# A change to a kernel

A Trainium2 kernel in raw Bass. Each change is traced through the code before it is run; then its result is given, and at the end why.

## The inputs

From the reference program:

~~~python
D_MODEL = 1024
BATCH = 1
SEQ = 256
DEPTH = 4
CHUNK = 64
N_MIXERS = 3
HEAD_DIM = 64
N_HEADS = D_MODEL // HEAD_DIM
D_FF = -(-8 * D_MODEL // (3 * 256)) * 256
RMS_EPS = 1e-6
ROPE_THETA = 10000.0
RW_DECAY_LORA = max(32, int(round(1.8 * D_MODEL ** 0.5 / 32)) * 32)
RW_AAA_LORA = max(32, int(round(1.8 * D_MODEL ** 0.5 / 32)) * 32)
RW_MV_LORA = max(32, int(round(1.3 * D_MODEL ** 0.5 / 32)) * 32)
RW_GATE_LORA = max(32, int(round(0.6 * D_MODEL ** 0.8 / 32)) * 32)
RW_GN_EPS = HEAD_DIM * 1e-5
SB_QBLOCK = 128
DS_TOPK_MAX = 256
DS_IDX_HEADS = 8
DS_IDX_DIM = 64
DS_QBLOCK = CHUNK
DS_IN_WIDTH = 3 * D_MODEL + DS_IDX_HEADS * DS_IDX_DIM + DS_IDX_DIM + DS_IDX_HEADS
N_RWKV = (DEPTH + 2) // 3
N_SB = (DEPTH + 1) // 3
N_DSA = DEPTH // 3
DEPTH_2 = 2
GRID_W = 64
CTX_LEN = 256
EPS = 1e-6
N_MOD = 9
D_FF_2 = 2816
CONV_A_W = 256
CONV_A_K = 3
SGU_W = 256
SGU_GROUPS = 4
SGU_GROUP_W = SGU_W // SGU_GROUPS
CHUNK_2 = 128
DA_HEADS = 4
DA_HEAD_DIM = 64
CONF_W = 256
def setup_inputs(seed=0):
    out = dict(first_inputs(seed))
    for name, value in second_inputs(seed + 1).items():
        if name != "x":
            out[name + "_2"] = value
    return out
def setup_inputs(seed=0):
    import zlib
    import numpy as np
    out = dict(_drawn_inputs(seed))
    spreads = {}
    factors = {'norm_mix': 3.098,
     'norm_ffn': 3.861,
     'rw_w1': 8.0,
     'rw_w2': 8.0,
     'rw_a0': 3.478,
     'rw_v0': 8.0,
     'rw_v1': 3.573,
     'rw_v2': 3.525,
     'rw_k_k': 5.325,
     'rw_k_a': 3.224,
     'rw_ln_w': 7.197,
     'rw_ln_b': 7.513,
     'ds_q_norm': 8.0,
     'ds_k_norm': 8.0,
     'norm_g_2': 4.588,
     'sgu_b_2': 56.1,
     'lam_p_2': 3.077,
     'subln_g_2': 200.0,
     'conf_db_2': 64.0,
     'conf_ln_g_2': 200.0,
     'conf_ln_b_2': 200.0,
     'final_g_2': 23.686}
    for name, (base, spread) in spreads.items():
        noise = np.random.default_rng([zlib.crc32(name.encode()), seed]).standard_normal(out[name].shape)
        drawn = base * np.exp(spread * noise) if base else spread * noise
        out[name] = jnp.asarray(drawn.astype(out[name].dtype))
    for name, factor in factors.items():
        out[name] = (out[name] * factor).astype(out[name].dtype)
    return out
~~~

## The kernel

This version passes the check below. Parts that the changes do not touch are left out, as marked.

~~~python
from contextlib import ExitStack, contextmanager
import numpy as np
import concourse.bass as bass
import concourse.mybir as mybir
F32 = mybir.dt.float32
F32R = mybir.dt.float32r
ACT = mybir.ActivationFunctionType
ALU = mybir.AluOpType
AX_X = mybir.AxisListType.X
P = 128
S = 256
TT = S // P
D = 1024
C = D // P
H = 16
DH = 64
# ... lines 17 to 19 left out
CHUNK = 64
NCH = S // CHUNK
# ... lines 22 to 30 left out
RING = 4
KPAN = 8
D2 = 2
N_MOD = 9
# ... lines 35 to 49 left out
class Counts:
# ... lines 51 to 57 left out
    def after(self, eng, sem, n=1):
        have = self.at(eng, sem) + n
        self.start(eng, sem, have)
        if (sem, name_of(eng)) in self.turns:
            i, per = self.turns[sem, name_of(eng)]
            assert have > 0
            return i * per + have
        return have if have > 0 else None
    @contextmanager
    def repeat(self, eng, n, per):
        with eng.Fori(0, n) as i:
            at = {sem: self.at(eng, sem) for sem in per}
            for sem, k in per.items():
                self.turns[sem, name_of(eng)] = (i, k)
            yield i
        for sem, k in per.items():
            assert self.at(eng, sem) == at[sem] + k
            self.start(eng, sem, at[sem] + n * k)
            del self.turns[sem, name_of(eng)]
class Projection:
    def __init__(self, name, steps, panels, tokens_out=False, direct=False):
        self.name, self.steps, self.panels = name, steps, panels
        self.tokens_out = tokens_out
        self.width = S if tokens_out else P
        self.direct = direct
        self.pps = len(panels)
        self.tiles = TT if tokens_out else 1 + max(p[4] for p in panels)
        self.body = RING // self.tiles
        self.n_panels = steps * self.pps
        self.n_tiles = 0 if direct else steps * self.tiles
# ... lines 88 to 93 left out
def constants():
# ... lines 95 to 100 left out
    half = DH // 2
# ... lines 102 to 136 left out
    at, cols, n = {}, [], 0
    for name, a in parts.items():
        a = np.asarray(a, np.float32)
        at[name] = (n, a.shape[1])
# ... lines 141 to 144 left out
    rows, at, n = [], {}, 0
# ... lines 146 to 148 left out
        at[name] = n
# ... lines 150 to 153 left out
    rows, at, n = [], {}, 0
    for name, k in (("conv_a_w_2", CA_K * D2), ("conf_dw_2", CF_K * D2), ("conf_db_2", D2),
                    ("conf_ln_g_2", D2), ("conf_ln_b_2", D2)):
        at[name] = n
        rows.append((name, n, k))
        n += k
    return rows, at, n
# ... lines 161 to 166 stand in the diff
            off = place[0] if at is None else at
            t = nc.alloc_sbuf_tensor_at(name, [P, cols], dt, offset=off)
            if at is None:
                place[0] += -(-cols * 4 // 64) * 64
            return t
        def sem(name):
            return ctx.enter_context(nc.semaphore(name))
# ... lines 174 to 191 stand in the diff
        eps = sb("eps", 2)
        STD = sb("STD", S)
# ... lines 194 to 199 stand in the diff
            w_at.append(place[0])
            W.append(sb(f"W{i}", C * S))
        HH = sb("HH", FC * S, F32R, at=w_at[0])
# ... lines 203 to 209 stand in the diff
        lwa2 = sb("lwa2", D)
        lg2 = sb("lg2", D)
        lgv2 = sb("lgv2", D)
        BRH, BRL = sb("BRH", 10 * S, F32R, at=l_at), sb("BRL", 10 * S, F32R, at=l_at + 10 * S * 4)
        assert place[0] <= nc.sbuf_usable_end, (place[0], nc.sbuf_usable_end)
        bank = [ctx.enter_context(nc.psum_tensor(f"bank{i}", [P, 512], F32)) for i in range(8)]
# ... lines 216 to 222 stand in the diff
            return VEC_v[:, :, VAT[name] + row:VAT[name] + row + 1].to_broadcast([P, C, S])
        counts = Counts()
        after, repeat = counts.after, counts.repeat
        const_landed = sem("const_landed")
        rows_landed = sem("rows_landed")
# ... lines 228 to 233 stand in the diff
        bank_free = sem("bank_free")
        operand_ready = sem("operand_ready")
        consts_set = sem("consts_set")
        vec_turned = sem("vec_turned")
        vec_ready = sem("vec_ready")
        x_turned = sem("x_turned")
# ... lines 240 to 245 stand in the diff
        silu_ready = sem("silu_ready")
        hidden_ready = sem("hidden_ready")
        dve_step = sem("dve_step")
# ... lines 249 to 262 left out
        direct_used = sem("direct_used")
# ... lines 264 to 298 left out
        hi_part = sem("hi_part")
# ... lines 300 to 327 left out
        AH_v, AL_v = v3(AH, AW), v3(AL)
# ... lines 329 to 334 left out
        order = []
        def plan(g):
            g.p0 = sum(x.n_panels for x in order)
            g.t0 = sum(x.n_tiles for x in order)
            order.append(g)
            G[g.name] = g
# ... lines 341 to 354 stand in the diff
                    plan(dense(f"sb.{n}", a["sb_w_qkv"][0], j * D, D, A, tokens_out=n == "v"))
                plan(dense("sb.out", a["sb_w_out"][0], 0, D, OUT))
            else:
                plan(dense("ds.q", a["ds_w_in"][0], 0, D, A))
                plan(dense("ds.qi", a["ds_w_in"][0], 3 * D, IDX_H * DH, A))
                plan(dense("ds.k", a["ds_w_in"][0], D, D, A))
                plan(dense("ds.v", a["ds_w_in"][0], 2 * D, D, A, tokens_out=True))
# ... lines 362 to 389 left out
        NORM_AFTER = {n: (X, True) for n in ("ffn0.down", "ffn1.down", "ffn2.down", "f21x.down")}
        NORM_AFTER |= {n: (CTX, True) for n in ("f10c.down", "f11c.down")}
        NORM_AFTER |= {n: (X, False) for n in ("f20c.down", "mix1c.v")}
        SPLIT_AFTER = {"rw0.out": "ffn0", "sb.out": "ffn1", "ds.out": "ffn2", "rw3.out": "ffn3", "ffn3.down": "f10x",
                       "f10x.down": "f10c", "mix0c.o": "f20c", "mix0x.o": "f20x", "f20x.down": "f11x",
                       "f11x.down": "f11c", "mix1x.o": "f21x"}
        def steps_of(eng, g, per, step, peel=False, last_straight=False):
            full = g.steps // g.body
            first = 1 if peel or any(counts.at(eng, x) < 0 for x in per) else 0
            last = full - (1 if last_straight else 0)
            for s in range(first * g.body):
                step(s, s % g.body)
            if last - first > 1:
# ... lines 403 to 405 left out
                begin = last * g.body
            else:
                begin = first * g.body
            for s in range(begin, g.steps):
                step(s, s % g.body)
        def load_panel(sp, g, s, slot, k=0):
# ... lines 412 to 430 stand in the diff
            behind_direct = at > 0 and order[at - 1].direct
            def step(s, j):
# ... lines 433 to 439 stand in the diff
                            sp.wait_ge(lo_ready, n)
                    load_panel(sp, g, s, slot, k)
            steps_of(sp, g, {lo_ready: g.body * g.pps}, step, peel=behind_direct)
        def pool_panels(pool, name):
            g = G[name]
            def step(s, j):
                for k, (_, _, _, nk, _, _) in enumerate(g.panels):
# ... lines 447 to 449 left out
                    pool.tensor_tensor(wlo[slot][:, 0:n], raw[slot][:, 0:n], whi[slot][:, 0:n],
                                                   ALU.subtract).then_inc(lo_ready, 1)
            steps_of(pool, g, {hi_ready: g.body * g.pps}, step)
        def act_round(act, g, q):
            slot, n = (g.p0 + q) % RING, g.panels[q % g.pps][3] * g.width
            act.wait_ge(raw_landed[slot], after(act, raw_landed[slot], 16))
            act.activation(whi[slot][:, 0:n], raw[slot][:, 0:n], ACT.Copy).then_inc(hi_ready, 1)
        def act_panels(act, name, work=None, by_hand=False, then=None):
            g = G[name]
            x_next, own = NORM_AFTER.get(name, (None, False))
            split_for = SPLIT_AFTER.get(name)
            at = order.index(g)
            following = order[at + 1] if at + 1 < len(order) else None
            def step(s, j):
                for k in range(g.pps):
                    act.wait_ge(panels_done, after(act, panels_done))
                    if work:
                        work(s, j, k)
                    q = j * g.pps + k + RING
                    if isinstance(s, int) and s * g.pps + k + RING >= g.n_panels:
                        if following and not following.direct:
                            act_round(act, following, s * g.pps + k + RING - g.n_panels)
                    else:
                        act_round(act, g, q)
# ... lines 474 to 483 stand in the diff
                    act_squares(act, x_next, s if own else min(C, squared[0] + 2))
            if by_hand:
                return lambda s: step(s, s % g.body)
            n = g.body * g.pps
            per = {panels_done: n, **{r: 16 * n // RING for r in raw_landed}}
            if work:
                per |= work.per
            if then:
                per |= then.per
# ... lines 493 to 509 stand in the diff
            if f.shift is None:
                return
            m = f.shift.unsqueeze(2)
# ... lines 513 to 534 stand in the diff
            if not split_for:
                dve_tiles(dve, name, take_residual(dve, x, gate))
                return
            tile = dve_tiles(dve, name, take_residual(dve, x, gate), by_hand=True)
            own = FFN[split_for].after_own
            for s in range(g.steps):
# ... lines 541 to 550 stand in the diff
        def act_squares(act, x, until):
            for c in range(squared[0], until):
                o = slice(c * S, (c + 1) * S)
                act.activation(W[8][:, o], x[:, o], ACT.Square).then_inc(squares_ready, 1)
            squared[0] = max(squared[0], until)
        def pe_panels(pe, name, fills=1, by_hand=False, chunked=False, chunk_ready=operand_ready, after_first=None):
            g = G[name]
            known = [0]
            if not chunked:
                pe.wait_ge(operand_ready, after(pe, operand_ready, fills))
# ... lines 561 to 564 left out
            def tokens_step(s, j):
                for k, (_, _, k0, nk, _, (oh, ol)) in enumerate(g.panels):
                    slot = (g.p0 + j * g.pps + k) % RING
                    pe.wait_ge(lo_ready, after(pe, lo_ready))
                    for tt in range(TT):
                        if k == 0:
                            free_bank()
                        ps = bank[(g.t0 + j * g.tiles + tt) % RING][:, 0:g.width]
# ... lines 573 to 578 left out
                    mm.then_inc(panels_done, 1)
            def step(s, j):
# ... lines 581 to 583 left out
                for k, (_, _, k0, nk, tile, (oh, ol)) in enumerate(g.panels):
                    slot = (g.p0 + j * g.pps + k) % RING
                    ps = bank[(g.t0 + j * g.tiles + tile) % RING]
                    if tile not in started:
                        free_bank()
                    pe.wait_ge(lo_ready, after(pe, lo_ready))
# ... lines 590 to 599 left out
                    mm.then_inc(panels_done, 1)
# ... lines 601 to 606 left out
        def dve_tiles(dve, name, take, per=None, by_hand=False):
            g = G[name]
            def step(s, j):
                dve.wait_ge(panels_done, after(dve, panels_done, g.pps))
# ... lines 611 to 615 left out
        def take_copy(dve, dst, scale=None):
            def take(s, j, banks):
# ... lines 618 to 620 left out
                else:
                    dve.tensor_scalar(o, banks[0][:, 0:S], scale, None, ALU.mult).then_inc(bank_free, 1)
            return take
        def take_tokens(dve, dst):
            def take(s, j, banks):
                for tt in range(TT):
                    dve.tensor_copy(dst[:, tt, bass.ds(s * S, S)], banks[tt][:, 0:S]).then_inc(bank_free, 1)
            return take
        def take_residual(dve, x, gate=None):
            def take(s, j, banks):
                o = x[:, bass.ds(s * S, S)]
                if gate is None:
                    dve.tensor_tensor(o, o, banks[0][:, 0:S], ALU.add).then_inc(bank_free, 1)
                else:
                    dve.scalar_tensor_tensor(o, banks[0][:, 0:S], gate[:, bass.ds(s, 1)], o,
                                                          ALU.mult, ALU.add).then_inc(bank_free, 1)
            return take
        def split(dve, src, dst=None):
            hi, lo = dst or A
            n = src.shape[1] // S
            src = src[:, :].rearrange("p (c t) -> p c t", t=S)
            dve.tensor_copy(hi[:, 0:n], src).then_inc(dve_step, 1)
            dve.wait_ge(dve_step, after(dve, dve_step))
            dve.tensor_tensor(lo[:, 0:n], src, hi[:, 0:n], ALU.subtract).then_inc(operand_ready, 1)
            dve.wait_ge(operand_ready, after(dve, operand_ready))
        def act_norm(act, x, h=None, shift=None):
# ... lines 647 to 649 left out
            act.activation(STD[:, :], bank[4][:, 0:S], ACT.Sqrt, bias=eps[:, 0:1], scale=1.0 / D).then_inc(std_ready, 1)
            if h is None:
                return
            for c in range(C):
                o, i = AH_v[:, c, 0:S], h[:, c * S:(c + 1) * S]
                act.wait_ge(h_ready, after(act, h_ready))
                if shift:
                    act.activation(o, i, ACT.Identity, bias=shift(c)).then_inc(hi_part, 1)
                else:
                    act.activation(o, i, ACT.Copy).then_inc(hi_part, 1)
# ... lines 660 to 664 left out
        def dve_norm(dve, x, gain, h, shift=None, to_operand=True):
# ... lines 666 to 668 left out
            def rest(c):
                o = slice(c * S, (c + 1) * S)
                dve.wait_ge(h_ready, after(dve, h_ready))
                dve.wait_ge(hi_part, after(dve, hi_part))
# ... lines 673 to 676 left out
                op.then_inc(operand_ready, 1)
# ... lines 678 to 684 left out
            if to_operand:
                rest(C - 2)
                rest(C - 1)
                dve.wait_ge(operand_ready, after(dve, operand_ready, C))
# ... lines 689 to 693 left out
        FFN = {}
# ... lines 695 to 699 left out
        def act_ffn(act, name):
# ... lines 701 to 703 left out
            def gate(s, j, k):
                if k == 0 and isinstance(s, int) and s == 0:
                    act.wait_ge(sums_ready, after(act, sums_ready))
                    act.activation(STD[:, :], bank[4][:, 0:S], ACT.Sqrt, bias=eps[:, 0:1], scale=1.0 / D).then_inc(std_ready, 1)
# ... lines 708 to 714 left out
                    op.then_inc(silu_ready, 1)
            gate.per = {gate_ready: 2}
# ... lines 717 to 724 stand in the diff
        def pe_ffn_down(pe, name, by_hand=False):
            return pe_panels(pe, f"{name}.down", chunked=True, chunk_ready=hidden_ready, by_hand=by_hand)
        def dve_ffn(dve, name):
            f = FFN[name]
            dve_low_parts(dve, name, C)
            low_made[0] = 0
            dve.wait_ge(operand_ready, after(dve, operand_ready, C))
# ... lines 732 to 736 left out
            def step(s, j):
                banks = [bank[(g.t0 + j * g.tiles + t) % RING] for t in range(g.tiles)]
                b = j % 2
                dve.wait_ge(panels_done, after(dve, panels_done))
# ... lines 741 to 743 left out
                dve.wait_ge(panels_done, after(dve, panels_done))
# ... lines 745 to 758 left out
                dve.tensor_tensor(HL[:, o], hidden, HH[:, o], ALU.subtract).then_inc(hidden_ready, 1)
# ... lines 760 to 763 left out
        def pe_heads(pe, mat, src, chunks=C, first=4):
# ... lines 765 to 776 left out
        def act_inverse_root(act, t):
            act.activation(t, t, ACT.Ln).then_inc(act_step, 1)
            act.wait_ge(act_step, after(act, act_step))
            act.activation(t, t, ACT.Exp, scale=-0.5).then_inc(root_ready, 1)
        RW_H, RW_D, RW_XA, RW_XB, RW_R, RW_K, RW_A, RW_CUM, RW_G = W[0], W[1], W[2], CTX, W[3], W[4], W[6], W[7], W[8]
        RW_Q, RW_P, RW_B, RW_C, RW_Y, RW_BONUS = W[3], W[0], W[1], W[4], W[6], W[2]
        lora_wa, lora_g, lora_gv = silu[0], silu[1], hid
        WEND = sb("WEND", C * NCH)
# ... lines 785 to 791 stand in the diff
        INV_BANKS = [(bank[0], bank[1], bank[2]), (bank[3], bank[4], bank[6])]
# ... lines 793 to 801 stand in the diff
        def lora_parts(layer):
            parts = [("w", RW_XB, lw1, L_W), ("a", RW_XB, la1, L_A)]
# ... lines 804 to 849 left out
        def act_lora(act, part, j):
# ... lines 851 to 862 left out
            dst = {"w": RW_CUM, "a": RW_A, "v": RW_XA, "g": RW_G}[name]
# ... lines 864 to 872 left out
        def act_rwkv(act, layer):
# ... lines 874 to 886 left out
            act.activation(RW_CUM[:, :], RW_XB[:, :], ACT.Exp, scale=-DECAY).then_inc(exp_ready, 1)
            act.activation(RW_XB[:, :], RW_XB[:, :], ACT.Exp, scale=DECAY).then_inc(exp_ready, 1)
            act_ada_rows(act, bank[0], ADA_FIRST)
            act_ada_place(act, layer // 3, bank[0], 0, ADA_FIRST)
            for ch in range(NCH):
                for k, t in enumerate((VT, BT, CT)):
                    act.wait_ge(turned_ready, after(act, turned_ready))
                    act.activation(t, bank[5 + k % 2][:, :], ACT.Copy).then_inc(turned_taken, 1)
                act.wait_ge(rhs_ready, after(act, rhs_ready))
                act.activation(RHS, bank[3][:, :], ACT.Copy).then_inc(rhs_taken, 1)
                for lv in range(1, 6):
                    for h, banks in zip(HALF, INV_BANKS):
                        act.wait_ge(inv_half, after(act, inv_half))
                        act.activation(IT[:, h], banks[0][:, h], ACT.Copy).then_inc(inv_half_taken, 1)
                act_ada_rows(act, ADA_BANK, 4)
                for h, banks in zip(HALF, INV_BANKS):
                    act.wait_ge(sol_ready, after(act, sol_ready))
                    act.activation(SOL[:, h], banks[0][:, h], ACT.Copy, scale=-1.0).then_inc(sol_taken, 1)
                act_ada_place(act, layer // 3, ADA_BANK, ADA_FIRST + 4 * ch, 4)
            out_panels = G[f"rw{layer}.out"]
            for slot in range(RING):
                counts.start(act, raw_landed[slot], 16 * out_panels.p0 // RING)
                act_round(act, out_panels, slot)
# ... lines 910 to 922 stand in the diff
            for k in range(ADA_N // P):
                mm = pe.transpose(ps[:, k * P:k * P + n], ada_tok[0:n, k * P:(k + 1) * P], const("ident")[0:n, 0:n])
            mm.then_inc(ada_turned, 1)
        def act_ada_rows(act, ps, groups):
            act.wait_ge(direct_used, after(act, direct_used, RING * groups))
            act.activation(ada_tok[0:32 * groups, :], ps[0:32 * groups, :], ACT.Copy).then_inc(ada_rows, 1)
        def act_ada_place(act, l, ps, first, groups):
            act.wait_ge(ada_turned, after(act, ada_turned))
            k = ADA_N // P
            o = both[l][:, first * k * 2:(first + groups) * k * 2].rearrange("p (g k s) -> p g k s", k=k, s=2)
            for g in range(groups):
                op = act.activation(o[:, g], ps[:, :].rearrange("p (k m) -> p k m", k=k)[:, :, 32 * g:32 * g + 2], ACT.Copy)
            op.then_inc(ada_ready, 1)
        def pe_ada_start(pe, layer):
# ... lines 937 to 945 stand in the diff
            halves = [[(c, slice(DH * hh, DH * hh + DH)) for c in range(C // 2 * h, C // 2 * (h + 1)) for hh in range(2)]
                      for h in range(2)]
            heads = halves[0] + halves[1]
            visits = [0]
# ... lines 950 to 960 stand in the diff
            for ch in range(NCH):
                def tok(t, c, r):
                    return t[r, c * S + ch * CHUNK:c * S + (ch + 1) * CHUNK]
                def sq(t, c, r):
                    return t[r, c * DH:(c + 1) * DH]
                for k, (l, r_) in enumerate(((RW_B, RW_P), (RW_P, RW_B), (RW_C, RW_P), (RW_B, RW_Q), (RW_C, RW_Q))):
# ... lines 967 to 1044 left out
        def dve_scan(dve, layer):
# ... lines 1046 to 1053 left out
            for ch in range(NCH):
                for k, (dst, mask) in enumerate(((N_, "before"), (L_, "below"), (GCP, "before"), (GBQ, "upto"), (GCQ, "upto"))):
                    dve.wait_ge(gram_ready, after(dve, gram_ready))
                    masked(dst, bank[k][:, :], mask).then_inc(gram_taken, 1)
# ... lines 1058 to 1067 left out
                for lv in range(1, 6):
                    for h, banks in zip(HALF, INV_BANKS):
                        dve.wait_ge(inv_off, after(dve, inv_off))
                        last = dve.tensor_tensor(IY[:, h], IY[:, h], banks[1][:, h], ALU.subtract)
                        if lv < 5:
                            dve.tensor_tensor(IX[:, h], IX[:, h], banks[2][:, h], ALU.subtract)
                            last = masked(LOFF[:, h], L_[:, h], f"lower{lv + 1}")
                        last.then_inc(inv_taken, 1)
                        dve.wait_ge(inv_taken, after(dve, inv_taken))
                for k, h in enumerate(HALF):
# ... lines 1078 to 1083 left out
                    src = STATE_BANKS[k][:, h]
                    if ch:
                        dve.tensor_tensor(STATE[:, h], STATE[:, h], src, ALU.add).then_inc(dve_step, 1)
                        dve.wait_ge(dve_step, after(dve, dve_step))
                        src = STATE[:, h]
                    dve.tensor_tensor(STATE[:, h].rearrange("p (c t) -> p c t", t=DH), src.rearrange("p (c t) -> p c t", t=DH),
                                      wend[:, cs, ch:ch + 1].to_broadcast([P, C // 2, DH]), ALU.mult).then_inc(state_ready, 1)
# ... lines 1091 to 1093 left out
        def dve_rwkv(dve, layer):
# ... lines 1095 to 1099 left out
            dve.tensor_tensor(d[:, :, 1:S], h[:, :, 0:S - 1], h[:, :, 1:S], ALU.subtract).then_inc(dve_step, 1)
# ... lines 1101 to 1133 left out
            if layer:
                dve.wait_ge(lora_mid, after(dve, lora_mid))
                dve.wait_ge(lora_taken, after(dve, lora_taken, 8))
                dve.tensor_tensor(RW_D[:, :], VF[:, :], V[:, :], ALU.subtract).then_inc(dve_step, 1)
# ... lines 1138 to 1142 left out
            dve.tensor_tensor(v3(kk), v3(RW_K), vec_b("rw_k_k", j), ALU.mult).then_inc(dve_step, 1)
# ... lines 1144 to 1147 left out
            dve.scalar_tensor_tensor(v3(t), v3(RW_A), -1.0, vec_b("rw_k_a", j), ALU.add, ALU.mult).then_inc(dve_step, 1)
            dve.wait_ge(dve_step, after(dve, dve_step))
            dve.scalar_tensor_tensor(RW_K[:, :], t[:, :], 1.0, RW_K[:, :], ALU.add, ALU.mult).then_inc(dve_step, 1)
            dve.wait_ge(dve_step, after(dve, dve_step))
            dve_heads(dve, lambda s, ps: dve.tensor_scalar(t[:, s], ps, KK_MIN, None, ALU.max)).then_inc(head_taken, 1)
# ... lines 1153 to 1161 left out
            dve.tensor_tensor(v3(b), v3(b), vec_b("rw_r_k", j), ALU.mult).then_inc(head_in, 1)
# ... lines 1163 to 1180 left out
            dve_heads(dve, lambda s, ps: dve.scalar_tensor_tensor(
                yc[:, s], ps, -1.0 / DH, y[:, s], ALU.mult, ALU.add)).then_inc(dve_step, 1)
# ... lines 1183 to 1208 left out
        SB_N = SB_AT[TT]
# ... lines 1210 to 1214 left out
        SB_BANK = (4, 5, 2, 3)
# ... lines 1216 to 1296 left out
        def dve_sb(dve, layer):
# ... lines 1298 to 1301 left out
            def masked(hd):
                b = hd % 4
                dve.wait_ge(exps_ready, after(dve, exps_ready))
                ps = bank[SB_BANK[b]][:, 0:SB_N]
# ... lines 1306 to 1362 left out
        def pe_ds(pe):
# ... lines 1364 to 1376 left out
            def index(hd):
                r, c = head_rows(hd)
                if hd >= 2:
                    pe.wait_ge(idx_act, after(pe, idx_act))
                for qt in range(TT):
                    mm = pe.matmul(bank[4 + hd % 2][:, qt * S:(qt + 1) * S],
                                   DS_QI[r, c * S + qt * P:c * S + (qt + 1) * P], DS_QI[r, 4 * S:5 * S],
                                   start=True, stop=True)
                mm.then_inc(idx_ready, 1)
# ... lines 1386 to 1441 left out
        def act_ds(act):
# ... lines 1443 to 1448 left out
            def index(n):
                act.wait_ge(idx_ready, after(act, idx_ready))
                if n >= 2:
                    act.wait_ge(idx_taken, after(act, idx_taken))
                act.activation(IDX[n % 2], bank[4 + n % 2][:, :], ACT.Relu).then_inc(idx_act, 1)
# ... lines 1454 to 1474 left out
            def turned(hd):
# ... lines 1476 to 1478 left out
                act.activation(DS_PT[hd % 2], bank[6 + hd % 2][:, :], ACT.Copy).then_inc(att_turned_taken, 1)
# ... lines 1480 to 1487 left out
        def dve_ds(dve, layer):
# ... lines 1489 to 1513 left out
            def mean_squares():
                dve_heads(dve, lambda s, ps: dve.tensor_scalar(DS_T[:, s], ps, 1.0 / DH, EPS, ALU.mult, ALU.add)).then_inc(head_taken, 1)
# ... lines 1516 to 1523 left out
            def index(hd):
                dve.wait_ge(idx_act, after(dve, idx_act))
                for qt in range(TT):
                    o = SC[:, qt * S:(qt + 1) * S]
                    op = dve.scalar_tensor_tensor(o, IDX[hd % 2][:, qt * S:(qt + 1) * S],
                                                  WI[:, qt * IDX_H + hd:qt * IDX_H + hd + 1], o, ALU.mult, ALU.add)
                op.then_inc(idx_taken, 1)
                dve.wait_ge(idx_taken, after(dve, idx_taken))
# ... lines 1532 to 1541 left out
            dve.wait_ge(bank_free, tiles_of("ds.k"))
# ... lines 1543 to 1578 left out
            def logits(hd):
# ... lines 1580 to 1584 left out
                dve.scalar_tensor_tensor(l, bank[4 + hd % 2][:, :], DH ** -0.5, SEL, ALU.mult, ALU.add).then_inc(dve_step, 1)
# ... lines 1586 to 1634 left out
        def sp_setup(sp):
# ... lines 1636 to 1638 left out
            for name, at, k in VEC_ROWS:
                sp.dma_start(ROWS[at:at + k, 0:D], table_view(name)).then_inc(rows_landed, 16)
# ... lines 1641 to 1649 left out
        def pe_turn_in(pe, src, quarters=((0, 0), (1, 1), (2, 2), (3, 3))):
# ... lines 1651 to 1656 left out
        def pe_setup(pe):
# ... lines 1658 to 1666 left out
            pe.transpose(bank[5][:, 2 * NV2:2 * NV2 + 12], ROWS3[0:12, :], const("ident")[0:12, 0:12]).then_inc(vec_turned, 1)
            pe.wait_ge(consts_set, after(pe, consts_set))
        def dve_turn_in(dve, dst, quarters=((0, 0), (1, 1), (2, 2), (3, 3))):
            for k, b in quarters:
                dve.wait_ge(x_turned, after(dve, x_turned))
                dve.tensor_copy(dst[:, k * 2 * S:(k + 1) * 2 * S], bank[b][:, :]).then_inc(x_ready, 1)
                dve.wait_ge(x_ready, after(dve, x_ready))
        def dve_setup(dve):
            dve.memset(eps[:, 0:1], EPS)
            dve.memset(cond[:, :], 0.0)
            dve.memset(ones[:, :], 1.0).then_inc(consts_set, 1)
# ... lines 1678 to 1684 stand in the diff
            dve.tensor_copy(VEC3[:, :], bank[5][:, 2 * NV2:2 * NV2 + 12]).then_inc(vec_ready, 1)
            dve.wait_ge(vec_ready, after(dve, vec_ready))
        def act_input(act):
            act.wait_ge(consts_set, after(act, consts_set))
            act.wait_ge(vec_ready, after(act, vec_ready, 2))
            act.wait_ge(x_ready, after(act, x_ready, 4))
        def pe_turn_out(pe, src):
            pe.wait_ge(turn_in, after(pe, turn_in))
            for k in range(4):
                tt, half = k // 2, k % 2
# ... lines 1695 to 1703 left out
        def sp_out(sp):
            for tt in range(TT):
                sp.wait_ge(out_ready, after(sp, out_ready, 2))
                sp.dma_start(out[0, tt * P:(tt + 1) * P, :], OUTROWS[:, tt * D:(tt + 1) * D]).then_inc(out_landed, 16)
# ... lines 1708 to 1730 left out
        def dve_lambda_out(dve, l):
            dve.wait_ge(lam_exp, after(dve, lam_exp))
            dve.tensor_tensor(LAM[:, 4:5], LAM[:, 1:2], LAM[:, 0:1], ALU.subtract).then_inc(dve_step, 1)
            dve.wait_ge(dve_step, after(dve, dve_step))
            dve.tensor_scalar(LAM[:, 5:6], LAM[:, 4:5], -lam_init[l], None, ALU.add).then_inc(dve_step, 1)
            dve.wait_ge(dve_step, after(dve, dve_step))
        def dve_modulation(dve, l):
            dve.wait_ge(ada_ready, (1 + NCH) * (l + 1))
            b4 = both[l][:, :].rearrange("p (n c s) -> p n c s", c=C, s=2)
            row = VAT["b_ada_2"] + l * N_MOD
            bias = VEC_v[:, :, row:row + N_MOD].rearrange("p c n -> p n c")
            for k, s in enumerate("xc"):
                m = MOD[l, s]
                dve.tensor_tensor(m.rearrange("p (n c) -> p n c", c=C), b4[:, :, :, k], bias, ALU.add).then_inc(dve_step, 1)
                dve.wait_ge(dve_step, after(dve, dve_step))
                for n in range(3):
                    g = VAT["norm_g_2"] + 3 * l + n
                    dve.scalar_tensor_tensor(
                        GAIN[l, s][:, n * C:(n + 1) * C], m[:, (3 * n + 1) * C:(3 * n + 2) * C], 1.0,
                        VEC_v[:, :, g], ALU.add, ALU.mult).then_inc(dve_step, 1)
# ... lines 1751 to 1759 left out
        def gain(l, s, n):
            return lambda c: GAIN[l, s][:, n * C + c:n * C + c + 1]
        def norm_ffn_gain(layer):
            return lambda c: vec("norm_ffn", layer, c)
        for layer in range(DEPTH):
# ... lines 1765 to 1832 left out
        def pe_total(pe, src, chunks=2):
# ... lines 1834 to 1837 left out
        def dve_layer_norm(dve, t):
# ... lines 1839 to 1847 left out
            def variance():
                dve.wait_ge(head_sums, after(dve, head_sums))
                dve.tensor_scalar(LN_STD, bank[4][:, 0:S], 1.0 / CF_W, EPS, ALU.mult, ALU.add).then_inc(head_taken, 1)
# ... lines 1851 to 1892 left out
        def act_diff(act, s):
# ... lines 1894 to 1902 left out
            def copied(u):
# ... lines 1904 to 1906 left out
                act.activation(DAT[u % 2][:, 0:nk], bank[6][:, 0:nk], ACT.Copy).then_inc(da_copied, 1)
# ... lines 1908 to 2372 left out
    table, at = constants()
# ... lines 2374 to 2381 left out
~~~

## The check

Each version is built for the chip and then run in the instruction-level simulator with its race detector on. The run must end, and the outputs must be finite and agree with the reference within bounds. A version can fail by a data race, a semaphore race, a deadlock, NaN or inf, wrong values, a read of memory that it has not written, or a refusal by the build. The simulator fills memory that was never written with NaN and refuses most reads of bytes that still belong to an earlier tile.

## Change 1, to the kernel above

~~~diff
--- before.py
+++ after.py
@@ -161,6 +161,11 @@
 def build(nc, a, out, CONST_AT):
     VEC_ROWS, VAT, NV = vector_rows()
     VEC2_ROWS, V2AT, NV2 = vector_rows_256()
+    ADA_N = 512
+    ADA_ROWS = D // RING
+    ADA_GROUPS = N_MOD * D // ADA_N
+    ADA_FIRST = ADA_GROUPS - 4 * NCH
+    ADA_SETS = 3
     with ExitStack() as ctx:
         place = [-(-nc.sbuf_base // 64) * 64]
         def sb(name, cols, dt=F32, at=None):
@@ -174,18 +179,19 @@
         def v3(t, n=S):
             return t[:, :].rearrange("p (c t) -> p c t", t=n)
         SLOT = KPAN * P
-        AW = S + 4
+        AW = S + 64
         raw = [sb(f"raw{i}", SLOT) for i in range(RING)]
         whi = [sb(f"whi{i}", SLOT, F32R) for i in range(RING)]
         wlo = [sb(f"wlo{i}", SLOT, F32R) for i in range(RING)]
+        ada_raw = [sb(f"ada_raw{i}", SLOT, at=place[0] - (2 * RING - i) * SLOT * 4) for i in range(2 * RING)]
         X = sb("X", C * S)
         CTX = sb("CTX", C * S)
         place[0] += 192
         a_at = place[0]
         AH, AL = sb("AH", C * AW, F32R), sb("AL", C * S, F32R)
+        VEC = sb("VEC", C * AW, at=a_at)
         place[0] += 64
         cst = sb("cst", sum(n for _, n in CONST_AT.values()))
-        VEC = sb("VEC", C * NV)
         VEC2 = sb("VEC2", 2 * NV2)
         VEC3 = sb("VEC3", 12)
         ones = sb("ones", P)
@@ -194,6 +200,7 @@
         RSTD = sb("RSTD", S)
         silu = [sb(f"silu{i}", S) for i in range(2)]
         hid = sb("hid", S)
+        place[0] += (64 - place[0]) % 256
         w_at = []
         W = []
         for i in range(9):
@@ -203,7 +210,7 @@
         HL = sb("HL", FC * S, F32R, at=w_at[0] + FC * S * 4)
         OUTH = sb("OUTH", C * S, F32R, at=w_at[7])
         OUTL = sb("OUTL", C * S, F32R, at=w_at[8])
-        SQSUM, SQ, SQLAST = (sb(f"sq{k}", S, at=w_at[5] + (C // 2 + k) * S * 4) for k in range(3))
+        SQSUM, SQLAST = (sb(f"sq{k}", S, at=w_at[5] + (C // 2 + k) * S * 4) for k in range(2))
         VF = sb("VF", C * S)
         l_at = place[0]
         lw1, la1, lg1, lv1 = sb("lw1", C * L_W), sb("la1", C * L_A), sb("lg1", C * L_G), sb("lv1", C * L_V)
@@ -216,7 +223,7 @@
         def const(name):
             o, n = CONST_AT[name]
             return cst[:, o:o + n]
-        VEC_v, VEC2_v = v3(VEC, NV), v3(VEC2, NV2)
+        VEC_v, VEC2_v = v3(VEC, AW)[:, :, AW - NV:AW], v3(VEC2, NV2)
         def vec(name, row, c):
             return VEC_v[:, c, VAT[name] + row:VAT[name] + row + 1]
         def vec_b(name, row):
@@ -228,6 +235,7 @@
         x_rows_landed = sem("x_rows_landed")
         lora_landed = sem("lora_landed")
         raw_landed = [sem(f"raw_landed{i}") for i in range(RING)]
+        ada_landed = [sem(f"ada_landed{i}") for i in range((ADA_SETS - 1) * RING)]
         hi_ready = sem("hi_ready")
         lo_ready = sem("lo_ready")
         panels_done = sem("panels_done")
@@ -240,6 +248,8 @@
         x_ready = sem("x_ready")
         squares_ready = sem("squares_ready")
         partial_squares = sem("partial_squares")
+        last_square = sem("last_square")
+        scaled_taken = sem("scaled_taken")
         gate_ready = sem("gate_ready")
         sums_ready = sem("sums_ready")
         std_ready = sem("std_ready")
@@ -341,14 +351,12 @@
         def plan_ffn(name, w_gate, gate_col, w_up, up_col, w_down, operand=A):
             plan(pair(f"{name}.up", w_gate, gate_col, C, w_up, up_col, C, F, operand, operand))
             plan(dense(f"{name}.down", w_down, 0, D, HID, kc=FC))
-        ADA_N = 512
-        ADA_ROWS = D // RING
-        ADA_PANELS = N_MOD * D // ADA_N * RING
         for layer in range(DEPTH):
             if layer % 3 == 0:
                 for j, n in enumerate("rkv"):
                     plan(dense(f"rw{layer}.{n}", a["rw_w_rkv"][layer // 3, j], 0, D, A))
-                plan(Projection(f"ada{layer // 3}", ADA_PANELS, [(a["w_ada_2"][layer // 3], 0, 0, C, 0, None)], direct=True))
+                plan(Projection(f"ada{layer // 3}", ADA_GROUPS * RING // ADA_SETS,
+                                [(a["w_ada_2"][layer // 3], 0, 0, C, 0, None)], direct=True))
                 plan(dense(f"rw{layer}.out", a["rw_w_out"][layer // 3], 0, D, OUT))
             elif layer % 3 == 1:
                 for j, n in enumerate("qkv"):
@@ -412,19 +420,32 @@
             w, col, k0, nk, _, _ = g.panels[k]
             src = w[k0 * P:(k0 + nk) * P, bass.ds(s * g.width + col, g.width)].rearrange("(c p) m -> p c m", p=P)
             sp.dma_start(raw[slot][:, 0:nk * g.width].rearrange("p (c m) -> p c m", m=g.width), src).then_inc(raw_landed[slot], 16)
+        def ada_slot(rnd, j):
+            k = rnd % ADA_SETS
+            return (raw[j], raw_landed[j]) if k == 0 else (ada_raw[(k - 1) * RING + j], ada_landed[(k - 1) * RING + j])
+        def ada_panel_of(rnd, j):
+            if rnd < ADA_FIRST:
+                return j % ADA_FIRST, rnd * (RING // ADA_FIRST) + j // ADA_FIRST
+            quad, quarter = divmod(rnd - ADA_FIRST, RING)
+            return ADA_FIRST + RING * quad + j, quarter
         def sp_direct(sp, name):
             g = G[name]
-            def load(group, j):
-                src = g.panels[0][0][j * ADA_ROWS:(j + 1) * ADA_ROWS, bass.ds(group * ADA_N, ADA_N)]
-                sp.dma_start(raw[j][:, :].rearrange("p (c m) -> p c m", m=ADA_N),
-                             src.rearrange("(c p) m -> p c m", p=P)).then_inc(raw_landed[j], 16)
-            for j in range(RING):
-                sp.wait_ge(lo_ready, after(sp, lo_ready))
-                load(0, j)
-            with repeat(sp, g.steps // RING - 1, {direct_used: RING}) as i:
+            w = g.panels[0][0]
+            used = int(name[3:]) * ADA_GROUPS * RING
+            before = sum(x.n_panels for x in order[:order.index(g)] if not x.direct)
+            for rnd in range(ADA_GROUPS):
+                if rnd == 1:
+                    sp.wait_ge(panels_done, before)
                 for j in range(RING):
-                    sp.wait_ge(direct_used, after(sp, direct_used))
-                    load(i + 1, j)
+                    if rnd == 0:
+                        sp.wait_ge(lo_ready, after(sp, lo_ready))
+                    elif rnd >= ADA_SETS:
+                        sp.wait_ge(direct_used, used + RING * (rnd - ADA_SETS) + j + 1)
+                    group, quarter = ada_panel_of(rnd, j)
+                    dst, landed = ada_slot(rnd, j)
+                    src = w[quarter * ADA_ROWS:(quarter + 1) * ADA_ROWS, group * ADA_N:(group + 1) * ADA_N]
+                    sp.dma_start(dst[:, :].rearrange("p (c m) -> p c m", m=ADA_N),
+                                 src.rearrange("(c p) m -> p c m", p=P)).then_inc(landed, 16)
         def sp_panels(sp, name):
             g = G[name]
             at = order.index(g)
@@ -433,7 +454,8 @@
                 for k in range(g.pps):
                     slot = (g.p0 + j * g.pps + k) % RING
                     if behind_direct and isinstance(s, int) and s * g.pps + k < RING:
-                        sp.wait_ge(direct_used, after(sp, direct_used))
+                        last = int(order[at - 1].name[3:]) * ADA_GROUPS * RING + RING * (ADA_GROUPS - ADA_SETS)
+                        sp.wait_ge(direct_used, last + s * g.pps + k + 1)
                     else:
                         n = after(sp, lo_ready)
                         if n is not None:
@@ -474,10 +496,9 @@
                     if then:
                         then(s, j, k)
                 if split_for:
-                    own_stream = FFN[split_for].after_own
-                    if own_stream and s > 0:
+                    if s > 0:
                         act.wait_ge(bank_free, g.t0 + s)
-                    act_high_parts(act, split_for, s if own_stream else s + 1)
+                    act_high_parts(act, split_for, chunks_until(FFN[split_for].after_own, s))
                 if x_next is not None and isinstance(s, int):
                     if own and s > squared[0]:
                         act.wait_ge(bank_free, g.t0 + s)
@@ -493,17 +514,34 @@
             steps_of(act, g, per, step, peel=then is not None, last_straight=True)
         squared = [0]
         high_made, low_made = [0], [0]
+        SCALED, SQUARE = bank[5][:, 0:S], bank[5][:, S:2 * S]
+        def chunks_until(own, s):
+            return s if own or s == 0 else s + 1
         def act_high_parts(act, name, until):
             f = FFN[name]
             for c in range(high_made[0], until):
-                act.activation(AH_v[:, c, 0:S], f.x[:, c * S:(c + 1) * S], ACT.Copy, scale=f.gain(c)).then_inc(hi_part, 1)
+                xc = f.x[:, c * S:(c + 1) * S]
+                if c == C - 1:
+                    act.wait_ge(partial_squares, after(act, partial_squares))
+                elif c:
+                    act.wait_ge(scaled_taken, after(act, scaled_taken))
+                act.activation(SCALED, xc, ACT.Copy, scale=f.gain(c))
+                if c < C - 1:
+                    act.activation(SQUARE, xc, ACT.Square)
+                act.activation(AH_v[:, c, 0:S], xc, ACT.Copy, scale=f.gain(c)).then_inc(hi_part, 1)
+                if c == C - 1:
+                    act.activation(SQLAST[:, :], xc, ACT.Square).then_inc(last_square, 1)
             high_made[0] = max(high_made[0], until)
         def dve_low_parts(dve, name, until):
-            f = FFN[name]
             for c in range(low_made[0], until):
                 dve.wait_ge(hi_part, after(dve, hi_part))
-                dve.scalar_tensor_tensor(AL_v[:, c, :], f.x[:, c * S:(c + 1) * S], f.gain(c), AH_v[:, c, 0:S],
-                                         ALU.mult, ALU.subtract).then_inc(operand_ready, 1)
+                dve.tensor_tensor(AL_v[:, c, :], SCALED, AH_v[:, c, 0:S], ALU.subtract).then_inc(operand_ready, 1)
+                if c == 0:
+                    dve.tensor_copy(SQSUM[:, :], SQUARE).then_inc(scaled_taken, 1)
+                elif c < C - 1:
+                    done = scaled_taken if c < C - 2 else partial_squares
+                    dve.wait_ge(scaled_taken, after(dve, scaled_taken))
+                    dve.tensor_tensor(SQSUM[:, :], SQUARE, SQSUM[:, :], ALU.add).then_inc(done, 1)
             low_made[0] = max(low_made[0], until)
         def dve_shift_columns(dve, name):
             f = FFN[name]
@@ -513,22 +551,6 @@
             dve.tensor_copy(AH_v[:, :, S:S + 1], m).then_inc(dve_step, 1)
             dve.wait_ge(dve_step, after(dve, dve_step))
             dve.tensor_tensor(AH_v[:, :, S + 1:S + 2], m, AH_v[:, :, S:S + 1], ALU.subtract)
-        def dve_partial_square(dve, name, c):
-            xc = FFN[name].x[:, c * S:(c + 1) * S]
-            dst = SQSUM if c == 0 else SQLAST if c == C - 1 else SQ
-            op = dve.tensor_tensor(dst[:, :], xc, xc, ALU.mult)
-            if c == C - 1:
-                op.then_inc(partial_squares, 1)
-                return
-            op.then_inc(dve_step, 1)
-            dve.wait_ge(dve_step, after(dve, dve_step))
-            if c:
-                op = dve.tensor_tensor(SQSUM[:, :], SQSUM[:, :], SQ[:, :], ALU.add)
-                if c == C - 2:
-                    op.then_inc(partial_squares, 1)
-                else:
-                    op.then_inc(dve_step, 1)
-                    dve.wait_ge(dve_step, after(dve, dve_step))
         def dve_residual(dve, name, x, gate=None, between=None):
             g = G[name]
             split_for = SPLIT_AFTER.get(name)
@@ -541,10 +563,7 @@
                 tile(s)
                 if s == 0:
                     dve_shift_columns(dve, split_for)
-                if own:
-                    dve.wait_ge(bank_free, g.t0 + s + 1)
-                dve_partial_square(dve, split_for, s)
-                dve_low_parts(dve, split_for, s if own else s + 1)
+                dve_low_parts(dve, split_for, chunks_until(own, s))
                 if between and s in between:
                     between[s]()
             dve.wait_ge(bank_free, tiles_of(name))
@@ -717,8 +736,8 @@
             act_panels(act, f"{name}.up", then=gate)
         def pe_ffn(pe, name):
             def norm_sums():
-                for k, t in enumerate((SQSUM, SQLAST)):
-                    pe.wait_ge(partial_squares, after(pe, partial_squares))
+                for k, (t, made) in enumerate(((SQSUM, partial_squares), (SQLAST, last_square))):
+                    pe.wait_ge(made, after(pe, made))
                     mm = pe.matmul(bank[4][:, 0:S], ones[:, :], t[:, :], start=k == 0, stop=k == 1)
                 mm.then_inc(sums_ready, 1)
             pe_panels(pe, f"{name}.up", chunked=True, after_first=norm_sums)
@@ -785,7 +804,7 @@
         Q4 = 512
         N_, GBQ, GCP, GCQ = (CTX[:, k * Q4:(k + 1) * Q4] for k in range(4))
         L_, VT, BT, CT = (W[7][:, k * Q4:(k + 1) * Q4] for k in range(4))
-        work = [sb(f"scan{k}", Q4, at=a_at + k * Q4 * 4) for k in range(7)]
+        work = [sb(f"scan{k}", Q4, at=l_at + k * Q4 * 4) for k in range(7)]
         IY, IX, IT, LOFF, RHS, SOL, STATE = (t[:, :] for t in work)
         KK_MIN = 1e-24
         HALF = [slice(h * Q4 // 2, (h + 1) * Q4 // 2) for h in range(2)]
@@ -793,9 +812,9 @@
         OUT_BANKS, STATE_BANKS = (bank[5], bank[4]), (bank[2], bank[6])
         ADA_BANK = bank[7]
         VISITS = 1 + 5 * 4 + 4
-        ADA_FIRST = N_MOD * D // ADA_N - 4 * NCH
+        ADA_VISITS = (0, 3, 6, 9, 12, 15, 18, 20)
         cond = sb("cond", C * 32)
-        ada_tok = sb("ada_tok", ADA_N, at=a_at + 7 * Q4 * 4)
+        ada_tok = sb("ada_tok", ADA_N, at=l_at + 7 * Q4 * 4)
         both = [sb(f"both{l}", N_MOD * C * 2) for l in range(D2)]
         def rw_values(layer):
             return VF if layer == 0 else W[5]
@@ -910,13 +929,18 @@
             act.wait_ge(head_taken, after(act, head_taken))
             act_inverse_root(act, RW_Y[:, :])
             act_panels(act, f"rw{layer}.out")
-        def pe_ada_panel(pe, group, j, ps, row):
-            pe.wait_ge(raw_landed[j], after(pe, raw_landed[j], 16))
-            for k in range(ADA_ROWS // P):
-                c = j * (ADA_ROWS // P) + k
-                mm = pe.matmul(ps[32 * row:32 * row + 32, :], cond[:, 32 * c:32 * c + 32], raw[j][:, k * ADA_N:(k + 1) * ADA_N],
+        def pe_ada_half(pe, rnd, half, ps):
+            for j in range(RING):
+                group, quarter = ada_panel_of(rnd, j)
+                row = group if group < ADA_FIRST else (group - ADA_FIRST) % RING
+                data, landed = ada_slot(rnd, j)
+                if half == 0:
+                    pe.wait_ge(landed, after(pe, landed, 16))
+                c = quarter * (ADA_ROWS // P) + half
+                mm = pe.matmul(ps[32 * row:32 * row + 32, :], cond[:, 32 * c:32 * c + 32], data[:, half * ADA_N:(half + 1) * ADA_N],
                                start=c == 0, stop=c == C - 1)
-            mm.then_inc(direct_used, 1)
+                if half == ADA_ROWS // P - 1:
+                    mm.then_inc(direct_used, 1)
         def pe_ada_turn(pe, ps, groups):
             n = 32 * groups
             pe.wait_ge(ada_rows, after(pe, ada_rows))
@@ -937,9 +961,9 @@
             for slot in range(RING):
                 counts.start(pe, raw_landed[slot], 16 * G[f"ada{layer // 3}"].p0 // RING)
             pe.wait_ge(bank_free, tiles_of(f"rw{layer}.v"))
-            for group in range(ADA_FIRST):
-                for j in range(RING):
-                    pe_ada_panel(pe, group, j, bank[0], group)
+            for rnd in range(ADA_FIRST):
+                for half in range(2):
+                    pe_ada_half(pe, rnd, half, bank[0])
             pe_ada_turn(pe, bank[0], ADA_FIRST)
         def pe_scan(pe, layer):
             V = rw_values(layer)
@@ -950,11 +974,12 @@
             def fill():
                 ch, v = visits[0] // VISITS, visits[0] % VISITS
                 visits[0] += 1
-                if v < 4 * RING:
+                if v in ADA_VISITS:
                     if ch and v == 0:
                         pe.wait_ge(ada_ready, after(pe, ada_ready))
-                    pe_ada_panel(pe, ADA_FIRST + 4 * ch + v // RING, v % RING, ADA_BANK, v // RING)
-                elif v == 4 * RING + 5:
+                    n = ADA_VISITS.index(v)
+                    pe_ada_half(pe, ADA_FIRST + RING * ch + n // 2, n % 2, ADA_BANK)
+                elif v == VISITS - 4:
                     pe_ada_turn(pe, ADA_BANK, 4)
             pe.wait_ge(scan_in, after(pe, scan_in))
             pe.wait_ge(ada_ready, after(pe, ada_ready))
@@ -1678,7 +1703,7 @@
             dve.wait_ge(consts_set, after(dve, consts_set))
             dve_turn_in(dve, X)
             dve.wait_ge(vec_turned, after(dve, vec_turned))
-            dve.tensor_copy(VEC[:, :], bank[4][:, 0:C * NV]).then_inc(vec_ready, 1)
+            dve.tensor_copy(VEC_v, bank[4][:, 0:C * NV].rearrange("p (c n) -> p c n", n=NV)).then_inc(vec_ready, 1)
             dve.wait_ge(vec_ready, after(dve, vec_ready))
             dve.wait_ge(vec_turned, after(dve, vec_turned))
             dve.tensor_copy(VEC2[:, :], bank[5][:, 0:2 * NV2])
~~~

### Trace

1. Hunks in order.
   - The ADA constants move to the top; `ADA_SETS = 3`.
   - `AW` grows to S+64. `ada_raw` gives eight slots placed below `place[0]`. `VEC` is placed at `a_at`, over AH.
   - W gets an alignment pad. `SQ` goes, and SQLAST moves to k=1.
   - `VEC_v` becomes the tail columns of each AH chunk.
   - New semaphores: `ada_landed` (8), `last_square`, `scaled_taken`.
   - The ada plan has fewer steps. `sp_direct` is unrolled over 18 rounds and three slot sets. `sp_panels` waits change after a direct.
   - `act_high_parts`, `dve_low_parts` and `chunks_until` go through bank 5; `dve_partial_square` is removed; `norm_sums` waits on two semaphores.
   - `work` and `ada_tok` move to `l_at`. `pe_ada_half` and `ADA_VISITS` replace the panel routine. The VEC copy gets a 3-D view.

2. Slots. SLOT is 1024 columns, 4096 bytes. `at=place[0] - (2 * RING - i) * SLOT * 4` puts ada_raw0..3 exactly on whi0..3 and ada_raw4..7 on wlo0..3. They are F32, as `cond` is, so the matmul operands have one dtype.

3. Can the DMA overwrite whi or wlo still in use? Round 1 is the first to write whi, behind `sp.wait_ge(panels_done, before)`. `before` counts every non-direct panel planned earlier, and each gives one increment with its last matmul. The PE waited on lo_ready for each, so ACT and Pool have finished writing too. Round 2 (wlo) follows on SP's stream. Round 0 waits lo_ready for each raw slot.

4. Refills. Round 3, j=0 waits direct_used 0+1, the first use of raw0. Round 10, j=2 waits 4·7+3=31, the use of round 7, j=2; both rounds have 10%3=7%3=1. Round 17, j=3 waits 60, the end of round 14. For ada1 `used`=72. Each slot has one DMA in flight per semaphore, so its 16 increments do not mix with another's.

5. Counts. ADA_GROUPS=18, steps=18·4/3=24. Rounds 0,3,…,15 use raw: six per slot, and 24/4=6, so `16 * out_panels.p0 // RING` agrees. `ada_landed` gets 96 per layer and the PE's `after` continues to 192 in the second.

6. Handing back after the direct. rw.out's first loads wait `last`+k+1 with last=60: round 15, the last use of raw. Rounds 16 and 17 still read whi and wlo. ACT reaches `act_round(act, out_panels, slot)` only after its last `act_ada_rows`, and it has then waited 4·(2+16)=72. Pool writes wlo behind hi_ready from those rounds. This closes.

7. Accumulation order. Rounds 0 and 1: j%2 is the group, quarter=2·rnd+j//2. Group 0 gets c = 0,2,1,3,4,6,5,7, so start is first and stop last. Later rounds: group=2+4·quad+j, row=j, c=2·quarter+half. Groups are open together in one bank, but on rows 32·row. The Trainium skill's PSUM page says a starting matmul clears the bits only of the quadrants it writes, and groups in different quadrants are independent.

8. Visits. Eight entries of ADA_VISITS cover four rounds in two halves, the last at v=20; the turn is at 25−4=21, as before. ACT waits its 16 increments after the five inverse levels. Could v=20 sit behind something ACT does later? VISITS is 1+20+4 and the PE's earlier visits belong to that 21; the exact fill calls are left out. The count places v=20 in the inverse levels, before the turn that needs ada_rows.

9. VEC inside AH. Stride is 320; VEC occupies [320−NV, 320). Printed AH writes are columns 0..S−1, S and S+1 (256, 257). NV≤62 keeps them apart; `vector_rows` is left out. The old bank copy requires only C·NV≤512, NV≤64. The visible rows (18 for b_ada, 6 for norm_g, norms, rw vectors) suggest about 60. VEC is written by the setup copy into `VEC_v` before `vec_ready`, and every printed read uses that view.

10. Who else writes at a_at? `work` and `ada_tok` did, 16384 bytes over AH and more; both move. Any other a_at user lies in lines left out.

11. l_at as scan space. With L_W=L_A=64, L_G=160, L_V=32 the first four are 2560 columns; lwa2 ends at 3584; ada_tok takes 3584..4095, inside lg2. ACT writes ada_tok after the two exps, and scan tiles are written behind `gram_ready`, whose PE work follows the lora products. The weights have no layer index, so they are loaded per layer; where the second load is issued is left out. Later SP loads in layer order wait on lo_ready rounds that ACT makes after the scan.

12. Split handshake. ACT at c writes SCALED and SQUARE, then AH with hi_part. ScalarE is strict FIFO on the skill's PSUM page, with updates firing on completion. DVE waits hi_part, subtracts, then adds SQUARE and signals. scaled_taken increments come from c=0..5 (6); ACT waits at c=1..6 (6); DVE waits at c=1..6, each its own preceding sum, which also covers SQSUM's read-after-write. c=6 signals partial_squares; ACT waits for it at c=7.

13. Bank 5 collisions in this pair? ACT's next write waits for DVE's SQUARE read, queued behind its SCALED read, and DVE reads only after hi_part, so the two engines alternate. The c=7 subtract has operand_ready; the PE's chunked up projection waits it, and ACT's later panels_done wait orders the next split. `tensor_tensor` has one PSUM input, which is legal. Out-projection operands derive from earlier bank 5 reads. Bodies passed as `between` are left out.

14. Deadlock in `chunks_until`? Not own: ACT at s=1 makes c=0, then needs scaled_taken while DVE is at tile 1. Tile 1 needs panels ACT has already seen done, so DVE proceeds. Own: ACT at s=2 makes c=1; DVE made c=0 at s=1. At s=7 both reach c=6, and c=7 is left to the FFN's start, where DVE calls `dve_low_parts(dve, name, C)`.

15. Removed bank_free wait in `dve_residual`: it served DVE's own read of x. DVE now reads SCALED instead. ACT reads x[c] after bank_free ≥ t0+s, s≥c+1 when own.

16. Sums. SQSUM is complete at partial_squares and SQLAST at last_square; the PE waits each once per FFN. SQLAST is at W5 chunk 5; HH and HL end at 44 chunks, W5 chunk 3. No overlap.

17. Space: AH grows 1920 bytes, VEC of about C·NV·4 goes, the pad is below 256. The total cannot be formed.

18. Weighing. No printed line gives a fault. The riskiest new access is the DMA into whi and wlo, closed by `sp.wait_ge(panels_done, before)` and ACT's 72 count. What remains is unseen users of a_at, bank 5 or the lora reload. The forecast is a pass.

Verdict before the run: it passes the check (chance of passing: 69 in 100).

### Result

The version passed the check. It also gave the right result on a Trainium2 chip.

## Why change 1 passed

A near version read memory that it had not written, or went out of bounds:

~~~text
RuntimeError: Attempt to read data for sbuf tensor VEC_73 (id: 30) accessed memory that's potentially conflicting with
  - scan0_110 (line 173, 
~~~

From that version to this one:

~~~diff
--- before.py
+++ after.py
@@ -805,5 +805,5 @@
         N_, GBQ, GCP, GCQ = (CTX[:, k * Q4:(k + 1) * Q4] for k in range(4))
         L_, VT, BT, CT = (W[7][:, k * Q4:(k + 1) * Q4] for k in range(4))
-        work = [sb(f"scan{k}", Q4, at=a_at + k * Q4 * 4) for k in range(7)]
+        work = [sb(f"scan{k}", Q4, at=l_at + k * Q4 * 4) for k in range(7)]
         IY, IX, IT, LOFF, RHS, SOL, STATE = (t[:, :] for t in work)
         KK_MIN = 1e-24
@@ -815,5 +815,5 @@
         ADA_VISITS = (0, 3, 6, 9, 12, 15, 18, 20)
         cond = sb("cond", C * 32)
-        ada_tok = sb("ada_tok", ADA_N, at=a_at + 7 * Q4 * 4)
+        ada_tok = sb("ada_tok", ADA_N, at=l_at + 7 * Q4 * 4)
         both = [sb(f"both{l}", N_MOD * C * 2) for l in range(D2)]
         def rw_values(layer):
~~~

VEC now occupies the unused tails of the AH chunks: `VEC = sb("VEC", C * AW, at=a_at)`, read through `v3(VEC, AW)[:, :, AW - NV:AW]`. Setup fills it once, and later code such as `dve_modulation` still reads it. Every writer at `a_at` must therefore leave columns 320-NV to 319 of each chunk alone.

The printed AH writes do: they reach columns 0 to 257 only.

Dense tiles there would not. The scan tiles are 512 columns, 2048 bytes each. At `a_at`, scan0 to scan4 would cover all 10240 bytes of AH and VEC, and scan0 alone the tail of chunk 0. The near version had `at=a_at + k * Q4 * 4`, and its message names exactly this pair: a read of VEC against `scan0`. Which reading instruction it was, the cut message does not say.

The line that keeps the change right is `at=l_at + k * Q4 * 4`, which puts the scan tiles over the lora weights. The second differing line, `ada_tok`, would have lain at bytes 14336 to 16383, inside AL and past VEC, so the message does not implicate it; moving it alone was not run.

The rule comes from the check's text and the message: most reads are refused where another tile has taken the bytes. On a chip the near version would likely have read scan data as parameters (not run).

The trace in hindsight. The forecast was right. Steps 9 to 11 decided it: VEC in the AH tails, `work` and `ada_tok` moved off `a_at`, and the new place at `l_at`. Step 10 did not spell out that scan0 would have overwritten VEC, and step 18 ranked the DMA into whi and wlo as riskier; the near run shows the scan tiles were the live danger.

Step 9 rested on a guess for NV ("about 60"), step 10 on unseen users of `a_at`, step 11 on the unseen reload of the lora weights, step 8 on unseen fill calls, and step 13 on unseen `between` bodies. The pass settles these for the simulator; the chip's right result is separate evidence.

To carry over. When a long-lived table is moved into the gaps of a strided buffer, list every other tile placed at that base address and check that each leaves the gaps alone for as long as the table is read.
